# A change to a kernel

A Trainium2 kernel in Tile. Each change is traced through the code before it is run; then its result is given, and at the end why.

## The inputs

From the reference program:

~~~python
D_MODEL = 1024
BATCH = 1
SEQ = 512
DEPTH = 2
CONV_CH = D_MODEL // 2
CONV_GROUPS = 8
CONV_WIDTH = 31
MLA_HEADS = 8
QK_NOPE = 64
QK_ROPE = 32
V_HEAD = 64
Q_LORA = 384
KV_LORA = 256
ROPE_THETA = 10000.0
Q_BLOCK = 128
MIX_WIDTH = CONV_CH + MLA_HEADS * V_HEAD
IN_COLS = 2 * CONV_CH + Q_LORA + KV_LORA + QK_ROPE
POOL_WINDOWS = (2, 4, 8, 16)
POOL_GROUPS = len(POOL_WINDOWS)
POOL_GROUP = D_MODEL // POOL_GROUPS
D_FF = 2816
FFN_CONV = 3
EPS = 1e-6
N_EVEN = (DEPTH + 1) // 2
N_ODD = DEPTH // 2
kernel_name = "hybrid_conv_mla_pool_convffn"
_drawn_inputs = setup_inputs
def setup_inputs(seed: int = 0) -> dict:
    key = jax.random.key(seed)
    ks = iter(jax.random.split(key, 40))
    f32 = jnp.float32
    def nrm(shape, fan_in):
        return jax.random.normal(next(ks), shape, f32) * (fan_in ** -0.5)
    def gain(shape):
        return 1.0 + 0.02 * jax.random.normal(next(ks), shape, f32)
    def bias(shape):
        return 0.02 * jax.random.normal(next(ks), shape, f32)
    x = jax.random.normal(next(ks), (BATCH, SEQ, D_MODEL), f32)
    offsets = jax.random.randint(next(ks), (BATCH, 1), 0, 1024, dtype=jnp.int32)
    positions = offsets + jnp.arange(SEQ, dtype=jnp.int32)[None, :]
    E, O, L = N_EVEN, N_ODD, DEPTH
    return {
        "x": x,
        "positions": positions,
        "norm_mix_e": gain((E, D_MODEL)),
        "w_in": nrm((E, D_MODEL, IN_COLS), D_MODEL),
        "conv_w": nrm((E, CONV_WIDTH, CONV_CH), CONV_WIDTH),
        "conv_b": bias((E, CONV_CH)),
        "conv_ln_g": gain((E, CONV_CH)),
        "conv_ln_b": bias((E, CONV_CH)),
        "q_norm_g": gain((E, Q_LORA)),
        "w_uq": nrm((E, Q_LORA, MLA_HEADS * (QK_NOPE + QK_ROPE)), Q_LORA),
        "kv_norm_g": gain((E, KV_LORA)),
        "w_ukv": nrm((E, KV_LORA, MLA_HEADS * (QK_NOPE + V_HEAD)), KV_LORA),
        "w_out": nrm((E, MIX_WIDTH, D_MODEL), MIX_WIDTH),
        "norm_mix_o": gain((O, D_MODEL)),
        "pool_w": nrm((O, POOL_GROUPS, POOL_GROUP, POOL_GROUP), POOL_GROUP),
        "pool_scale": gain((O, D_MODEL)),
        "norm_ffn": gain((L, D_MODEL)),
        "w_up": nrm((L, D_MODEL, 2 * D_FF), D_MODEL),
        "ffn_conv_w": nrm((L, FFN_CONV, D_FF), FFN_CONV),
        "ffn_conv_b": bias((L, D_FF)),
        "w_down": nrm((L, D_FF, D_MODEL), D_FF),
        "final_norm": gain((D_MODEL,)),
    }
def setup_inputs(seed=0):
    import zlib
    import numpy as np
    out = dict(_drawn_inputs(seed))
    spreads = {}
    factors = {'norm_mix_e': 5.066,
     'conv_b': 15.982,
     'conv_ln_g': 71.815,
     'conv_ln_b': 81.901,
     'q_norm_g': 8.0,
     'kv_norm_g': 8.0,
     'norm_mix_o': 36.251,
     'pool_scale': 41.488,
     'norm_ffn': 13.082,
     'ffn_conv_b': 19.75,
     'final_norm': 20.335}
    for name, (base, spread) in spreads.items():
        noise = np.random.default_rng([zlib.crc32(name.encode()), seed]).standard_normal(out[name].shape)
        drawn = base * np.exp(spread * noise) if base else spread * noise
        out[name] = __import__('jax').numpy.asarray(drawn.astype(out[name].dtype))
    for name, factor in factors.items():
        out[name] = (out[name] * factor).astype(out[name].dtype)
    return out
~~~

## The kernel

This version passes the check below.

~~~python
import math
from contextlib import ExitStack
import concourse.bass as bass
import concourse.tile as tile
from concourse import mybir
from concourse._compat import with_exitstack
F32 = mybir.dt.float32
F32R = mybir.dt.float32r
I32 = mybir.dt.int32
AF = mybir.ActivationFunctionType
ALU = mybir.AluOpType
AX = mybir.AxisListType
P = 128
S = 512
DM = 1024
KD = DM // P
DFF = 2816
NF = DFF // P
HEADS = 8
CW = 31
EPS = 1e-6
SCALE = 1.0 / math.sqrt(96.0)
NEG = -3.0e36
WINDOWS = (2, 4, 8, 16)
BIG = 1.5 * 2.0**23
HUGE = 1.5 * 2.0**34
TURN_LIMIT = 0.4999999
RSQRT_MAGIC = float(0x5F3759DF)
C_NE, C_CB, C_LG, C_LB, C_QG, C_KG, C_NO, C_PS, C_NF, C_FN = 0, 8, 12, 16, 20, 23, 25, 33, 41, 57
C_CW = 65
C_FW = C_CW + CW * 4
C_FB = C_FW + 2 * 3 * NF
N_COL = C_FB + 2 * NF
WARM = 40
PE_TAPS = 16
W_PAD, T_PAD, R_PAD = 48, 80, 184
GLU, LAT, BLK, END = 3, 4, 2, 0
@with_exitstack
def kernel_body(
    ctx: ExitStack,
    tc: tile.TileContext,
    xT: bass.AP,
    pos: bass.AP,
    cols: bass.AP,
    w_in0: bass.AP,
    w_in1: bass.AP,
    w_uq: bass.AP,
    w_ukv: bass.AP,
    w_out: bass.AP,
    pool_w: bass.AP,
    w_up: bass.AP,
    w_down: bass.AP,
    turns: bass.AP,
    squares: bass.AP,
    mask: bass.AP,
    bands: bass.AP,
    out: bass.AP,
):
    nc = tc.nc
    act, dve, pool, pe = nc.scalar, nc.vector, nc.gpsimd, nc.tensor
    p_c = ctx.enter_context(tc.tile_pool(name="consts", bufs=1))
    p_x = ctx.enter_context(tc.tile_pool(name="resid", bufs=KD))
    p_w = ctx.enter_context(tc.tile_pool(name="weights", bufs=3))
    p_t = ctx.enter_context(tc.tile_pool(name="temps", bufs=8))
    p_s = ctx.enter_context(tc.tile_pool(name="small", bufs=16))
    p_d = ctx.enter_context(tc.tile_pool(name="bounce", bufs=1, space=bass.MemoryType.DRAM))
    p_ps = ctx.enter_context(tc.tile_pool(name="psum", bufs=6, space=bass.MemoryType.PSUM))
    count = [0]
    def uid(s):
        count[0] += 1
        return f"{s}{count[0]}"
    def bank():
        return p_ps.tile([P, S], F32, tag="ps", name=uid("ps"))
    def aux(tag="aux"):
        return p_ps.tile([P, S], F32, tag=tag, bufs=1, name=uid(tag))
    def temp():
        return p_t.tile([P, 2 + S], F32, tag="t", name=uid("t"))[:, :S]
    def small(n=4, dt=F32):
        return p_s.tile([P, 8], dt, tag=f"s{dt}", name=uid("s"))[:, :n]
    def split(dst, src):
        i = act.copy(dst[0], src)
        dve.tensor_tensor(dst[1], src, dst[0].bitcast(F32), op=ALU.subtract)
        return i
    def split_scaled(dst, src, scale):
        act.activation(dst[0], src, AF.Copy, scale=scale)
        dve.scalar_tensor_tensor(
            dst[1], src, scale, dst[0].bitcast(F32), op0=ALU.mult, op1=ALU.subtract
        )
    def mm3(ps, a, b, start, stop):
        pe.matmul(ps, a[0], b[0], start=start, stop=False)
        pe.matmul(ps, a[0], b[1], start=False, stop=False)
        pe.matmul(ps, a[1], b[0], start=False, stop=stop)
    def pair(t, lo=0, hi=S):
        if isinstance(t, tuple):
            return t[0][:, lo:hi], t[1][:, lo:hi]
        return t[:, 0, lo:hi], t[:, 1, lo:hi]
    def halves(pl, tag, n, bufs):
        hl = [[pl.tile([P, S], F32R, tag=tag + i, bufs=bufs, name=uid(tag + i)) for _ in range(n)]
              for i in "hl"]
        return list(zip(*hl))
    def part(w, i, n=P):
        return w[0][:, i * n : (i + 1) * n], w[1][:, i * n : (i + 1) * n]
    def rows_of(t, a, b):
        return t[a:b, 0, :], t[a:b, 1, :]
    stream = (
        [(w_in0[k], 512) for k in range(KD)]
        + [(w_in1[m], 1024) for m in (4, 5, 6, 7, 8, 9, 0, 1, 2, 3)]
        + [(w_uq[0], 768), (w_ukv[0], 1024), (w_ukv[1], 1024)]
        + [(w_uq[i], 768) for i in (1, 2, 3)]
        + [(w_out[i], 1024) for i in (0, 1, 2, 4, 5, 6, 3, 7)]
    )
    for l in range(2):
        if l:
            stream += [(pool_w[i], 1024) for i in range(2)]
        stream += [(w_up[2 * NF * l + i], 1024) for i in range(2 * NF)]
        stream += [(w_down[NF * l + i], 1024) for i in range(NF)]
    raws, ready = [], []
    p_w.tile([P, W_PAD], F32, tag="pad", bufs=1, name="w_pad")
    given = [0]
    def fetch():
        src, n = stream[len(raws)]
        raw = p_w.tile([P, 1024], F32, tag="raw", name=uid("raw"))[:, :n]
        nc.sync.dma_start(raw, src)
        raws.append(raw)
    def prepare():
        i = len(ready)
        if i == len(raws):
            fetch()
        n = stream[i][1]
        hi = p_w.tile([P, 1024], F32R, tag="hi", name=uid("hi"))[:, :n]
        lo = p_w.tile([P, 1024], F32R, tag="lo", name=uid("lo"))[:, :n]
        copied = split((hi, lo), raws[i])
        raws[i] = None
        ready.append((hi, lo))
        return copied
    def weights(ahead=1):
        given[0] += 1
        while len(ready) < min(given[0] + ahead, len(stream)):
            prepare()
        w = ready[given[0] - 1]
        ready[given[0] - 1] = None
        return w
    idle = p_c.tile([P, P], mybir.dt.bfloat16, name="idle")
    dve.memset(idle, 0.0)
    p_t.tile([P, T_PAD], F32, tag="pad", bufs=1, name="t_pad")
    misc = p_s.tile([P, 24], F32, tag="misc", bufs=1, name="misc")
    spare, floor, q_scale = misc[:, 0:1], misc[:, 4:8], misc[:, 8:12]
    mv = misc[:, 12:20].rearrange("p (a b) -> p a b", b=2)
    dve.memset(spare, 1.0)
    act.activation(spare, spare, AF.Copy)
    ps = bank()
    for _ in range(WARM):
        pe.matmul(ps[:, :P], idle, idle, start=True, stop=True)
    col = p_c.tile([P, N_COL], F32, name="col")
    nc.sync.dma_start(col[:, :C_CW], cols[:, :C_CW])
    def c(i):
        return col[:, i : i + 1]
    sq = p_c.tile([P, 3, P], F32, name="sq")
    ident, ones, fold_kr = sq[:, 0, :], sq[:, 1, :], sq[:, 2, :]
    causal = p_c.tile([P, S], F32, name="causal")
    held = []
    def behind(i):
        held[:] = [i]
    def rsqrt(v, n=4):
        t, y, w = small(n, I32), small(n), small(n)
        dve.tensor_scalar(t, v.bitcast(I32), 1, None, op0=ALU.logical_shift_right)
        dve.tensor_scalar(
            y.bitcast(I32), t, -1.0, RSQRT_MAGIC, op0=ALU.mult, op1=ALU.add
        )
        for _ in range(3):
            dve.tensor_tensor(w, y, y, op=ALU.mult)
            dve.scalar_tensor_tensor(w, w, -0.5, v, op0=ALU.mult, op1=ALU.mult)
            last = dve.scalar_tensor_tensor(y, w, 1.5, y, op0=ALU.add, op1=ALU.mult)
        behind(last)
        return y
    class Squares:
        def __init__(self, n, engine=None):
            self.n, self.parts, self.engine = n, [], engine or pool
        def add(self, src, last=False):
            t = p_t.tile([P, S], F32, tag="sqr", bufs=3, name=uid("sqr"))
            act.activation(t, src, AF.Square)
            if self.parts and not last:
                self.engine.tensor_tensor(self.parts[0], self.parts[0], t, op=ALU.add)
            else:
                self.parts.append(t)
    def rstd(stats, blocks=range(4), floor=None, keep=None):
        ps = aux()
        nb = len(blocks)
        v = small(nb * len(stats))
        for k, st in enumerate(stats):
            for i, b in enumerate(blocks):
                at = 2 * (nb * k + i)
                for n, t in enumerate(st.parts):
                    pe.matmul(
                        ps[:, at : at + 2], t[:, b * P : (b + 1) * P], ones[:, 0:2],
                        start=n == 0, stop=n == len(st.parts) - 1,
                    )
            cols_of = ps[:, 2 * nb * k : 2 * nb * (k + 1) : 2]
            vk = v[:, nb * k : nb * (k + 1)]
            if floor is None:
                dve.tensor_scalar(vk, cols_of, 1.0 / st.n, EPS, op0=ALU.mult, op1=ALU.add)
            else:
                dve.scalar_tensor_tensor(
                    vk, cols_of, 1.0 / st.n, floor, op0=ALU.mult, op1=ALU.add
                )
        if keep is not None:
            dve.tensor_scalar(keep, v, EPS, None, op0=ALU.mult)
        return rsqrt(v, nb * len(stats))
    def spread_bank(r, blocks=2, tag="aux"):
        ps = aux(tag)
        for i in range(blocks):
            d = p_t.tile([P, P], F32, tag="diag", bufs=3, name=uid("d"))
            dve.tensor_scalar(d, ident, r[:, i : i + 1], None, op0=ALU.mult)
            pe.matmul(ps[:, i * P : (i + 1) * P], ones, d, start=True, stop=True)
        return ps[:, : blocks * P]
    def spread(r, dst):
        act.copy(dst, spread_bank(r, 4))
    def rows_tile():
        return p_t.tile([P, S], F32, tag="rows", bufs=2, name=uid("rows"))
    p_pad = tc.alloc_tile_pool(name="pad", bufs=1, side="right")
    p_pad.tile([P, R_PAD], F32, name="pad")
    p_m = tc.alloc_tile_pool(name="mixer", bufs=1, side="left", reuse_waits="tile")
    p_xg = tc.alloc_tile_pool(name="xg0", bufs=KD, side="right", reuse_waits="tile")
    def xg_tiles(pl):
        return halves(pl, "xg", KD, KD)
    x = []
    xg = xg_tiles(p_xg)
    stat = Squares(DM)
    for k in range(KD):
        xk = p_x.tile([P, S], F32, tag="x", name=uid("x"))
        nc.sync.dma_start(xk, xT[k * P : (k + 1) * P, :])
        x.append(xk)
        fetch()
        if k < 3:
            opened = prepare()
        split_scaled(pair(xg[k]), xk, c(C_NE + k))
    nc.sync.dma_start(sq, squares)
    nc.sync.dma_start(col[:, C_CW:], cols[:, C_CW:])
    pos_i = p_t.tile([P, 64], I32, tag="rope_i", bufs=1, name="pos_i")
    nc.sync.dma_start(pos_i, pos)
    dig = p_t.tile([P, 6], F32, tag="rope_d", bufs=1, name="dig")
    nc.sync.dma_start(dig, turns)
    nc.sync.dma_start(causal, mask)
    ah = p_t.tile([P, 64], F32R, tag="rope_h", bufs=1, name="ah")
    rt = temp().rearrange("p (j t) -> p j t", t=64)
    pr, rd = (
        p_m.tile([P, 2, S], F32, tag="k", bufs=2, name=uid("rope"))
        .rearrange("p a b -> p (a b)")[:, :640].rearrange("p (j t) -> p j t", t=64)
        for _ in range(2)
    )
    ang, al, yt, yc, rr = (rt[:, i, :] for i in range(5))
    trig = rt[:, 5:8, :]
    ctab = [p_m.tile([P, S], F32, name=f"ctab{e}") for e in range(2)]
    ktab = p_m.tile([P, S], F32, tag="q", bufs=3, name="ktab")
    def fold(v, r, m):
        dve.tensor_scalar(r, v, m, -m, op0=ALU.add, op1=ALU.add)
        dve.tensor_tensor(v, v, r, op=ALU.subtract)
    def rotary():
        dve.tensor_copy(yt, pos_i)
        dve.tensor_scalar(ang, yt, dig[:, 0:1], None, op0=ALU.mult)
        dve.tensor_copy(ah, ang)
        dve.tensor_tensor(al, ang, ah.bitcast(F32), op=ALU.subtract)
        for j in range(5):
            d = dig[:, 1 + j : 2 + j]
            dve.tensor_scalar(pr[:, 2 * j, :], ah.bitcast(F32), d, None, op0=ALU.mult)
            dve.tensor_scalar(pr[:, 2 * j + 1, :], al, d, None, op0=ALU.mult)
        fold(pr, rd, HUGE)
        fold(pr, rd, BIG)
        dve.tensor_reduce(yt, pr.rearrange("p j t -> p t j"), axis=AX.X, op=ALU.add)
        fold(yt, rr, BIG)
        dve.tensor_scalar(yc, yt, 0.25, None, op0=ALU.add)
        fold(yc, rr, BIG)
        for v in (yt, yc):
            dve.tensor_scalar(v, v, -TURN_LIMIT, TURN_LIMIT, op0=ALU.max, op1=ALU.min)
        for i, (v, s) in enumerate(((yc, 1.0), (yt, -1.0), (yt, 1.0))):
            act.activation(trig[:, i, :], v, AF.Sin, scale=s * 2.0 * math.pi)
        bounce = p_d.tile([64, S], F32, name="rope_rows")
        for g, i in enumerate((0, 0, 1, 2)):
            nc.sync.dma_start(
                bounce[g * 16 : (g + 1) * 16, :].rearrange("f (b t) -> (f b) t", b=8),
                trig[:, i, :],
            )
        pool.memset(ctab[0][0:64, :], 1.0)
        pool.memset(ctab[1][64:128, :], 1.0)
        nc.sync.dma_start(ctab[0][64:128, :], bounce)
        nc.sync.dma_start(ctab[1][0:64, :], bounce)
        nc.sync.dma_start(ktab[0:64, :], bounce)
        nc.sync.dma_start(ktab[64:128, :], bounce)
    with tc.issue_after(opened.ins):
        for k in range(KD):
            stat.add(x[k])
    acc4 = [bank() for _ in range(4)]
    for k in range(KD):
        w = weights(2)
        for m in range(4):
            mm3(acc4[m], part(w, m), pair(xg[k]), k == 0, k == KD - 1)
        if k == 5:
            r0 = rstd([stat], keep=floor)
    rows0 = rows_tile()
    spread(r0, rows0)
    rotary()
    def project():
        w = weights()
        ps = bank()
        for k in range(KD):
            mm3(ps, part(w, k), pair(xg[k]), k == 0, k == KD - 1)
        return ps
    u, ys, work, pe_work = [], [], [], []
    def conv(m):
        cw = C_CW + CW * m
        side = p_m.tile([P, S], F32, tag="side", bufs=4, name=uid("side"))
        ys.append(side)
        st = {}
        def open_acc():
            st["acc"] = aux("conv")
            act.activation(
                st["acc"], u[m][:, CW - 1 : CW - 1 + S], AF.Identity,
                bias=c(C_CB + m), scale=c(cw + CW - 1),
            )
        def pe_tap(j):
            if j == 0:
                st["acc"] = aux()
            d = p_m.tile([P, P], F32, tag="tapped", bufs=4, name=uid("tap"))
            pool.tensor_scalar(d, ident, c(cw + j), None, op0=ALU.mult)
            pe.matmul(st["acc"], d, u[m][:, j : j + S], start=j == 0, stop=j == PE_TAPS - 1)
        def tap(j):
            while m == 3 and pe_work:
                pe_work.pop(0)()
            if not st:
                open_acc()
            i = dve.scalar_tensor_tensor(
                st["acc"], u[m][:, j : j + S], c(cw + j), st["acc"],
                op0=ALU.mult, op1=ALU.add,
            )
            if held:
                tc.add_manual_dep(
                    i.ins, held.pop().ins.name,
                    mybir.DependencyInfo(
                        mybir.DependencyClass.NoSync, mybir.DependencyReason.DATA
                    ),
                    reason="background",
                )
        def close():
            bias = c(C_CB + m) if m == 3 else 0.0
            act.activation(side, st["acc"], AF.Identity, bias=bias, scale=1.0)
        n_pe = PE_TAPS if m == 3 else 0
        pe_work.extend((lambda j=j: pe_tap(j)) for j in range(n_pe))
        work.extend((lambda j=j: tap(j)) for j in range(n_pe, CW if m == 3 else CW - 1))
        work.append(close)
    def pump(nd, np_=0):
        for _ in range(min(np_, len(pe_work))):
            pe_work.pop(0)()
        for _ in range(min(nd, len(work))):
            work.pop(0)()
    def glu(ps_a, ps_g):
        t = temp()
        dve.tensor_tensor(t, ps_g, rows0, op=ALU.mult)
        s = temp()
        act.activation(s, t, AF.Sigmoid)
        if len(u) == 3:
            act.activation(spare, s[:, 0:1], AF.Exp)
        dve.tensor_tensor(s, s, rows0, op=ALU.mult)
        ut = p_m.tile([P, 640], F32, tag="u", bufs=4, name=uid("u"))[:, : CW - 1 + S]
        pool.memset(ut[:, : CW - 1], 0.0)
        dve.tensor_tensor(ut[:, CW - 1 :], ps_a, s, op=ALU.mult)
        u.append(ut)
        conv(len(u) - 1)
    def s4():
        return p_m.tile([P, 2, S], F32R, tag="s4", bufs=8, name=uid("s4"))
    glu(acc4[0], acc4[1])
    glu(acc4[2], acc4[3])
    def latent(n, gain, width):
        parts, stat = [], Squares(width, dve)
        for m in range(n):
            ps = project()
            parts.append(s4())
            split_scaled(pair(parts[m]), ps, c(gain + m))
            stat.add(ps)
            pump(LAT)
        return parts, stat
    cq, stat_q = latent(3, C_QG, 384)
    ckv, stat_kv = latent(2, C_KG, 256)
    ps = project()
    dve.tensor_tensor(ktab, ktab, rows0, op=ALU.mult)
    kt = temp()
    dve.tensor_tensor(kt, ps, ktab, op=ALU.mult)
    r = rstd([stat_q, stat_kv], floor=floor)
    r_q, r_kv = r[:, 0:4], r[:, 4:8]
    dve.tensor_scalar(q_scale, r_q, SCALE, None, op0=ALU.mult)
    for _ in range(2):
        ps_a = project()
        pump(GLU)
        ps_g = project()
        glu(ps_a, ps_g)
        pump(GLU)
    p_xg.release()
    p_a = tc.alloc_tile_pool(name="attn", bufs=1, side="right", reuse_waits="tile")
    keys = [p_m.tile([P, 2, S], F32, tag="k", bufs=2, name=f"keys{i}") for i in range(2)]
    def keys_of(hp):
        ps = bank()
        for k in range(2):
            mm3(ps, part(wk, k * 4 + hp), pair(ckv[k]), k == 0, k == 1)
        if hp == 0:
            spread(r_kv, rows_kv)
        ks = keys[hp % 2]
        for e in range(2):
            a, b = e * 64, e * 64 + 64
            dve.tensor_tensor(ks[a:b, e, :], ps[a:b, :], rows_kv[a:b, :], op=ALU.mult)
    qs, probs, pts, sums, att = {}, {}, {}, {}, []
    wq = [None]
    def queries(h):
        e = h % 2
        if e == 0:
            wq[0] = weights()
        ps = bank()
        for k in range(3):
            mm3(ps, part(wq[0], e * 3 + k), pair(cq[k]), k == 0, k == 2)
        q = p_m.tile([P, S], F32, tag="q", bufs=3, name=uid("q"))
        dve.tensor_tensor(q, ps, ctab[e], op=ALU.mult)
        qs[h] = q
    def scores(h):
        q, key = qs.pop(h), keys[h // 2 % 2][:, h % 2, :]
        pb = p_a.tile([P, 1280], F32, tag="prob", bufs=3, name=uid("prob"))
        mx, nb, ls = small(), small(), small()
        blocks, at = [], 0
        for i in range(4):
            w = (i + 1) * P
            ps = bank()
            pe.matmul(ps[:, :w], q[:, i * P : (i + 1) * P], key[:, :w], start=True, stop=True)
            p = pb[:, at : at + w]
            at += w
            dve.tensor_tensor_reduce(
                out=p, in0=ps[:, :w], in1=causal[:, S - w :], scale=1.0,
                scalar=-3.0e38, op0=ALU.add, op1=ALU.max, accum_out=mx[:, i : i + 1],
            )
            blocks.append(p)
            if i % 2:
                two = slice(i - 1, i + 1)
                dve.scalar_tensor_tensor(
                    nb[:, two], mx[:, two], -1.0, q_scale[:, two], op0=ALU.mult, op1=ALU.mult
                )
                for n in (i - 1, i):
                    act.activation(
                        blocks[n], blocks[n], AF.Exp, bias=nb[:, n : n + 1],
                        scale=q_scale[:, n : n + 1], accum_out=ls[:, n : n + 1],
                    )
            pump(BLK, i % 2)
        dve.reciprocal(ls, ls)
        for i in range(4):
            act.activation(blocks[i], blocks[i], AF.Copy, scale=ls[:, i : i + 1])
        probs[h] = blocks
        sums[h] = ls[:, 3:4]
    def transposes(h):
        blocks = probs.pop(h)
        pt = p_a.tile([P, 1280], F32, tag="pt", bufs=2, name=uid("pt"))
        at, views = 0, []
        for js in ((0,), (1, 3), (2,)):
            ps = bank()
            n = 0
            for j in js:
                views.append((j, pt[:, at + n : at + n + S - j * P]))
                for i in range(j, 4):
                    pe.transpose(ps[:, n : n + P], blocks[i][:, j * P : (j + 1) * P], ident)
                    n += P
            act.copy(pt[:, at : at + n], ps[:, :n])
            at += n
        pts[h] = [v for _, v in sorted(views, key=lambda v: v[0])]
    def values(h):
        hp, e = h // 2, h % 2
        if e == 0:
            att.append(s4())
        ps = bank()
        for j, pt in enumerate(pts.pop(h)):
            pe.matmul(
                ps[:, j * P :], vals[j][:, hp * P : (hp + 1) * P], pt,
                start=j == 0, stop=j == 3,
            )
        a = e * 64
        split(rows_of(att[hp], a, a + 64), ps[a : a + 64, :])
    rows_kv = rows_tile()
    queries(0)
    queries(1)
    ps = bank()
    pe.matmul(ps, fold_kr, kt, start=True, stop=True)
    for ks in keys:
        act.copy(ks[64:128, 0, :], ps[64:128, :])
        act.copy(ks[0:64, 1, :], ps[0:64, :])
    wk = weights()
    keys_of(0)
    wv = weights()
    vals = []
    for j in range(4):
        ps = bank()
        for k in range(2):
            mm3(ps, pair(ckv[k], j * P, (j + 1) * P), part(wv, k, S), k == 0, k == 1)
        v = p_a.tile([P, S], F32, tag="v", bufs=4, name=uid("v"))
        act.activation(v, ps, AF.Copy, scale=r_kv[:, j : j + 1])
        vals.append(v)
    for h in range(HEADS):
        scores(h)
        if h % 2 == 0 and h + 2 < HEADS:
            keys_of(h // 2 + 1)
        if h >= 1:
            transposes(h - 1)
        if h + 2 < HEADS:
            queries(h + 2)
        if h >= 2:
            values(h - 2)
        pump(END)
    pump(200, 200)
    accs = []
    def half(mp, ts, ks, first, w):
        if first and ks[0] == 0:
            accs.extend((bank(), bank()))
        for k in ks:
            for m in range(2):
                mm3(
                    accs[2 * mp + m], part(w, k * 2 + m), pair(ts[k]),
                    first and k == 0, not first and k == 3,
                )
    last_sum = sums[HEADS - 1]
    values(HEADS - 2)
    w0 = weights()
    half(0, att, (0, 1, 2), True, w0)
    transposes(HEADS - 1)
    act.activation(spare, last_sum, AF.Silu)
    w1 = weights()
    half(1, att, (0, 1, 2), True, w1)
    yts = []
    for i in range(4):
        ps = aux(("aux", "conv")[i % 2])
        for m in range(4):
            pe.transpose(ps[:, m * P : (m + 1) * P], ys[m][:, i * P : (i + 1) * P], ident)
        st = p_s.tile([P, 6], F32, tag="bn", bufs=2, name=uid("bn"))
        dve.bn_stats(out=st, in_=ps)
        dve.bn_aggr(out=mv[:, i, :], in_=st)
        yn = temp()
        act.copy(yn, ps)
        yts.append(yn)
    values(HEADS - 1)
    half(0, att, (3,), True, w0)
    half(1, att, (3,), True, w1)
    v = small()
    dve.tensor_scalar(v, mv[:, :, 1], EPS, None, op0=ALU.add)
    r_ln = rsqrt(v)
    for i in range(4):
        dve.tensor_scalar(
            yts[i], yts[i], mv[:, i, 0:1], r_ln[:, i : i + 1],
            op0=ALU.subtract, op1=ALU.mult,
        )
    us = []
    w2 = weights()
    for m in range(4):
        if m % 2 == 0:
            half(2, att, (m, m + 1), True, w2)
        ps = aux(("aux", "conv")[m % 2])
        for i in range(4):
            pe.transpose(ps[:, i * P : (i + 1) * P], yts[i][:, m * P : (m + 1) * P], ident)
        t = temp()
        act.activation(t, ps, AF.Silu, bias=c(C_LB + m), scale=c(C_LG + m))
        um = s4()
        split(pair(um), t)
        us.append(um)
    p_a.release()
    p_xg = tc.alloc_tile_pool(name="xg1", bufs=KD, side="right", reuse_waits="tile")
    xg = xg_tiles(p_xg)
    stat = Squares(DM)
    def residual(ps, m, gain, scale=None, apart=False):
        if scale is None:
            dve.tensor_tensor(x[m], ps, x[m], op=ALU.add)
        else:
            dve.scalar_tensor_tensor(x[m], ps, scale, x[m], op0=ALU.mult, op1=ALU.add)
        apart = apart and m == KD - 1
        if apart:
            stat.add(x[m], last=True)
        if gain is not None:
            split_scaled(pair(xg[m]), x[m], c(gain + m))
        if not apart:
            stat.add(x[m])
    ws = [weights(0), weights(0), weights(0)]
    for k in range(4):
        for m in range(6):
            mm3(accs[m], part(ws[m // 2], k * 2 + m % 2), pair(us[k]), False, k == 3)
    for m in range(6):
        residual(accs[m], m, C_NF)
    half(3, att, range(4), True, weights())
    half(3, us, range(4), False, weights())
    for m in (6, 7):
        residual(accs[m], m, C_NF)
    p_m.release()
    p_g = tc.alloc_tile_pool(name="gate", bufs=NF, side="left", reuse_waits="tile")
    def gslots(n):
        return halves(p_g, "g", n, NF)
    def up(layer):
        rows = rows_tile()
        fw = C_FW + layer * 3 * NF
        gs, slots = [], gslots(NF)
        def gate(f, pu, pv):
            ut = p_t.tile([P, 2 + S], F32, tag="t", name=uid("t"))
            pool.memset(ut[:, 0:2], 0.0)
            dve.tensor_tensor(ut[:, 2 : 2 + S], pu, rows, op=ALU.mult)
            a = temp()
            act.activation(
                a, ut[:, 2 : 2 + S], AF.Identity,
                bias=c(C_FB + layer * NF + f), scale=c(fw + 2 * NF + f),
            )
            for j in range(2):
                dve.scalar_tensor_tensor(
                    a, ut[:, j : j + S], c(fw + j * NF + f), a, op0=ALU.mult, op1=ALU.add
                )
            act.activation(a, a, AF.Silu)
            b = temp()
            dve.tensor_tensor(b, pv, rows, op=ALU.mult)
            dve.tensor_tensor(b, a, b, op=ALU.mult)
            split(pair(slots[f]), b)
            gs.append(slots[f])
        wu, wv = weights(), weights()
        pu, pv = bank(), bank()
        for k in range(KD):
            mm3(pu, part(wu, k), pair(xg[k]), k == 0, k == KD - 1)
            mm3(pv, part(wv, k), pair(xg[k]), k == 0, k == KD - 1)
        held = [(pu, pv)]
        for f in range(1, NF):
            pu = project()
            if f == 2:
                spread(r, rows)
            pv = project()
            held.append((pu, pv))
            if f == 1:
                r = rstd([stat])
            else:
                while held:
                    gate(len(gs), *held.pop(0))
        return gs
    def down(gs, gain):
        nonlocal stat
        stat = Squares(DM)
        ws = {}
        for m in range(KD):
            if m == KD - 1 and gain is None:
                return last_down(gs, ws)
            ps = bank()
            for f in range(NF):
                n = m * NF + f
                if n % 8 == 0:
                    ws[n // 8] = weights()
                mm3(ps, part(ws[n // 8], n % 8), pair(gs[f]), f == 0, f == NF - 1)
            residual(ps, m, gain, apart=True)
            if gain is None:
                act.activation(x[m], x[m], AF.Copy, scale=c(C_FN + m))
    def last_down(gs, ws):
        m, H = KD - 1, S // 2
        done = p_t.tile([P, S], F32, tag="sqr", bufs=3, name=uid("sqr"))
        stat.parts.append(done)
        def finish(h, rows):
            a, b = h * H, (h + 1) * H
            copy = temp()[:, :H]
            act.copy(copy, rows)
            os = [t for pair_ in gslots(2) for t in pair_]
            for lo, eng, queue in (
                (0, dve, nc.sync), (6, pool, nc.scalar), (2, dve, nc.sync), (4, dve, nc.sync)
            ):
                o = os.pop(0).bitcast(F32).rearrange("p (m t) -> p m t", t=H)
                r = rows if eng is dve else copy
                for k in range(2):
                    eng.tensor_tensor(o[:, k, :], x[lo + k][:, a:b], r, op=ALU.mult)
                queue.dma_start(
                    out[lo * P : (lo + 2) * P, a:b].rearrange("(m p) t -> p m t", p=P), o
                )
        def last_rstd():
            v, y, w = small(2), small(2), small(2)
            for i in range(2):
                ps = (rest[i])[:, 0:2]
                pe.matmul(ps, done[:, (2 + i) * P : (3 + i) * P], ones[:, 0:2], start=False, stop=True)
                dve.tensor_scalar(
                    v[:, i : i + 1], ps[:, 0:1], 1.0 / DM, EPS, op0=ALU.mult, op1=ALU.add
                )
            act.activation(y, v, AF.Sqrt)
            dve.reciprocal(y, y)
            dve.tensor_tensor(w, y, y, op=ALU.mult)
            dve.scalar_tensor_tensor(w, w, -0.5, v, op0=ALU.mult, op1=ALU.mult)
            dve.scalar_tensor_tensor(y, w, 1.5, y, op0=ALU.add, op1=ALU.mult)
            return y
        for h in range(2):
            a, b = h * H, (h + 1) * H
            ps = bank()
            for f in range(NF):
                n = m * NF + f
                if n // 8 not in ws:
                    ws[n // 8] = weights()
                g = pair(gs[f], a, b)
                mm3(ps[:, :H], part(ws[n // 8], n % 8), g, f == 0, f == NF - 1)
                if h and f == 2:
                    r = rstd([stat], (0, 1))
                if h and f == 9:
                    finish(0, spread_bank(r))
                if h and f == 12:
                    rest = [aux(t) for t in ("aux", "conv")]
                    for i in range(2):
                        pe.matmul(
                            rest[i][:, 0:2], stat.parts[0][:, (2 + i) * P : (3 + i) * P],
                            ones[:, 0:2], start=True, stop=False,
                        )
            xm = x[m][:, a:b]
            dve.tensor_tensor(xm, ps[:, :H], xm, op=ALU.add)
            dve.tensor_tensor(done[:, a:b], xm, xm, op=ALU.mult)
            act.activation(xm, xm, AF.Copy, scale=c(C_FN + m))
            if h == 0:
                act.activation(spare, xm[:, 0:1], AF.Sqrt, scale=0.0)
        finish(1, spread_bank(last_rstd()))
    gs = up(0)
    down(gs, C_NO)
    firsts, mids = gslots(2), gslots(2)
    raw = p_w.tile([P, 1024], F32, tag="raw", name="band_raw")
    nc.sync.dma_start(raw, bands[:, 0:1024])
    for i in range(2):
        split(firsts[i], raw[:, i * S : (i + 1) * S])
    for i in range(2):
        raw = p_w.tile([P, 1024], F32, tag="raw", name=uid("band_raw"))[:, :768]
        nc.sync.dma_start(raw, bands[:, 1024 + 768 * i : 1792 + 768 * i])
        for n in range(2):
            act.copy(mids[i][n][:, :384], raw[:, n * 384 : (n + 1) * 384])
    zs, zps, zslots = [], [], gslots(8)
    for h in range(2):
        w = weights()
        for i in range(4):
            ps = aux("conv") if (h, i) == (0, 3) else bank()
            for g in range(2):
                for k in range(2):
                    mm3(
                        ps[:, g * 256 : (g + 1) * 256],
                        pair(xg[4 * h + 2 * g + k], i * P, (i + 1) * P),
                        part(w, 2 * g + k, 256), k == 0, k == 1,
                    )
            zps.append((i, ps))
            if (h, i) == (0, 2):
                r = rstd([stat])
            if (h, i) >= (0, 2):
                while zps:
                    i, ps = zps.pop(0)
                    z = zslots[len(zs)]
                    split_scaled(pair(z), ps, r[:, i : i + 1])
                    zs.append(z)
    stat = Squares(DM)
    p_xg.release()
    p_xg = tc.alloc_tile_pool(name="xg2", bufs=KD, side="right", reuse_waits="tile")
    xg = xg_tiles(p_xg)
    for m in range(KD):
        g, h = m // 2, m // 4
        ps = bank()
        for i in (0, 2, 1, 3):
            z = pair(zs[4 * h + i], (m % 4) * P, (m % 4 + 1) * P)
            q0 = min(i * P, 256)
            o = ps[:, q0 : q0 + 256]
            if i == 0:
                b, b_lo = part(firsts[g // 2], g % 2, 256)
            else:
                b0 = 0 if i == 3 else P
                b = mids[g // 2][g % 2][:, b0 : b0 + 256]
            pe.matmul(o, z[0], b, start=i == 0, stop=False)
            pe.matmul(o, z[1], b, start=False, stop=i == 3)
            if i == 0:
                pe.matmul(o, z[0], b_lo, start=False, stop=False)
        residual(ps, m, C_NF + KD, c(C_PS + m))
    gs = up(1)
    down(gs, None)
    p_xg.release()
    p_pad.release()
    p_g.release()
def layout(inputs):
    import numpy as np
    a = {k: np.asarray(v) for k, v in inputs.items()}
    f32 = np.float32
    def tiles(w, n=1024):
        return np.ascontiguousarray(w.reshape(-1, P, n))
    def by_col(w):
        K, M = w.shape
        return w.reshape(K // P, P, M // P, P).transpose(2, 1, 0, 3)
    o = {}
    o["xT"] = np.ascontiguousarray(a["x"][0].T)
    o["pos"] = np.ascontiguousarray(np.tile(a["positions"].reshape(8, 64), (16, 1)))
    cols = [
        v.reshape(-1, P)
        for v in (
            a["norm_mix_e"], a["conv_b"], a["conv_ln_g"], a["conv_ln_b"], a["q_norm_g"],
            a["kv_norm_g"], a["norm_mix_o"], a["pool_scale"], a["norm_ffn"], a["final_norm"],
            a["conv_w"][0].T.reshape(4, P, CW).transpose(0, 2, 1), a["ffn_conv_w"],
            a["ffn_conv_b"],
        )
    ]
    o["cols"] = np.ascontiguousarray(np.concatenate(cols, 0).T)
    w = a["w_in"][0]
    ag = [w[:, i * P : (i + 1) * P] for i in range(8)]
    o["w_in0"] = tiles(np.concatenate([ag[0], ag[4], ag[1], ag[5]], 1), 512)
    kr = w[:, 1664:1696]
    kr = np.concatenate([kr, kr[:, 16:], kr[:, :16]], 1)
    cq, ckv = w[:, 1024:1408], w[:, 1408:1664]
    rest = np.concatenate([ag[2], ag[6], ag[3], ag[7], cq, ckv, kr, kr], 1)
    o["w_in1"] = tiles(by_col(rest))
    w = a["w_uq"][0].reshape(384, HEADS, 96)
    nope, rope = w[:, :, :64], w[:, :, 64:]
    rope = np.concatenate([rope, rope[:, :, 16:], rope[:, :, :16]], 2)
    w = np.concatenate([nope, rope], 2)
    w[:, 1::2] = np.concatenate([rope, nope], 2)[:, 1::2]
    w = w.reshape(3, P, 4, 2, P).transpose(2, 1, 3, 0, 4)
    o["w_uq"] = tiles(w, 768)
    w = a["w_ukv"][0].reshape(2, P, HEADS, 2, 64).transpose(3, 1, 0, 2, 4)
    o["w_ukv"] = tiles(w)
    w = a["w_out"][0].reshape(2, 4, P, 4, 256).transpose(0, 3, 2, 1, 4)[::-1]
    o["w_out"] = tiles(w)
    w = a["pool_w"][0].reshape(2, 2, 2, P, 256).transpose(0, 3, 1, 2, 4)
    o["pool_w"] = tiles(w)
    ups, downs = [], []
    for l in range(2):
        t = by_col(a["w_up"][l]).reshape(2, NF, P, 1024)
        ups.append(t.transpose(1, 0, 2, 3).reshape(2 * NF, P, 1024))
        t = a["w_down"][l].reshape(NF, P, KD, P).transpose(2, 0, 1, 3)
        t = t.reshape(NF, 8, P, P).transpose(0, 2, 1, 3)
        downs.append(t.reshape(NF, P, 1024))
    o["w_up"] = np.ascontiguousarray(np.concatenate(ups, 0))
    o["w_down"] = np.ascontiguousarray(np.concatenate(downs, 0))
    turns = np.zeros((P, 6), f32)
    freq = 1.0 / (f32(10000.0) ** (np.arange(0, 32, 2, dtype=f32) / f32(32)))
    turns[:, 0] = np.repeat(freq.astype(f32), 8)
    turns[:, 1:] = [float.fromhex(h) for h in (
        "0x1.45ep-3", "0x1.306p-15", "0x1.b9p-28", "0x1.c88p-39", "0x1.529fc2p-54")]
    o["turns"] = turns
    sq = np.zeros((P, 3, P), f32)
    sq[:, 0] = np.eye(P)
    sq[:, 1] = 1.0
    i = np.arange(P)
    sq[:, 2] = (i[:, None] < 64) & (i[:, None] % 32 == i[None, :] % 32)
    o["squares"] = sq
    m = np.zeros((P, S), f32)
    m[:, S - P :] = np.where(i[:, None] >= i[None, :], 0.0, NEG)
    o["mask"] = m
    b = np.zeros((P, 2560), f32)
    for g, w in enumerate(WINDOWS):
        t = np.arange(256)
        inside = (t[None, :] >= i[:, None]) & (t[None, :] < i[:, None] + w)
        eye = t[None, :] == i[:, None]
        b[:, g * 256 : (g + 1) * 256] = inside / np.minimum(t + 1, w)[None, :] - eye
        s = 1024 + g * 384 + P
        b[:, s : s + 256] = inside / w - eye
    o["bands"] = b
    return o
_OUTS = [((DM, S), "float32")]
def kernel(**inputs):
    import numpy as np
    import concourse.bacc as bacc
    from concourse.bass_utils import run_bass_kernel_spmd
    nc = bacc.Bacc("TRN2", target_bir_lowering=False, num_devices=1)
    arrays, args = {}, []
    for name, a in layout(inputs).items():
        arrays[f"in_{name}_dram"] = a
        args.append(
            nc.dram_tensor(
                f"in_{name}_dram", a.shape, mybir.dt.from_np(a.dtype), kind="ExternalInput"
            ).ap()
        )
    for i, (shape, dtype) in enumerate(_OUTS):
        dt = mybir.dt.from_np(np.dtype(dtype))
        args.append(nc.dram_tensor(f"out_{i}_dram", shape, dt, kind="ExternalOutput").ap())
    with tile.TileContext(nc) as tc:
        kernel_body(tc, *args)
    r = run_bass_kernel_spmd(nc, [arrays], core_ids=[0])
    return np.ascontiguousarray(r.results[0]["out_0_dram"].T)[None]
~~~

## The check

Each version is built for the chip and then run in the instruction-level simulator with its race detector on. The run must end, and the outputs must be finite and agree with the reference within bounds. A version can fail by a data race, a semaphore race, a deadlock, NaN or inf, wrong values, a read of memory that it has not written, or a refusal by the build. The simulator fills memory that was never written with NaN and refuses most reads of bytes that still belong to an earlier tile. Tile gives a tile its slot at its first write; tiles of one tag take their slots in the order in which the code first writes them, while other ready work may be reordered; a deadlock over slots is found when the kernel is built. The race detector takes semaphore waits and drains, with what follows from them, as order. Queue order serves between TensorE's matmuls and transposes, except in the row-tile case below; on another engine it does not order a compute instruction's write after an earlier compute instruction's read, whatever the distance. It also counts as data races, when nothing orders them, two engines on one PSUM bank and 32-partition quadrant, reads included; two matmuls from different row tiles of one tiling mode into one bank and quadrant; and two Pool instructions in which different Q7 cores both read or both write the same 16 partitions, the cores being counted from each operand's start partition. A wait on an engine's compute instruction covers its earlier compute instructions. Most reads of SBUF or PSUM bytes last written under another tensor's name are refused, padding included.

## Change 1, to the kernel above

~~~diff
--- before.py
+++ after.py
@@ -33,7 +33,7 @@
 N_COL = C_FB + 2 * NF
 WARM = 40
 PE_TAPS = 16
-W_PAD, T_PAD, R_PAD = 48, 80, 184
+W_PAD, T_PAD, R_PAD = 80, 16, 120
 GLU, LAT, BLK, END = 3, 4, 2, 0
 @with_exitstack
 def kernel_body(
@@ -127,8 +127,8 @@
         if i == len(raws):
             fetch()
         n = stream[i][1]
-        hi = p_w.tile([P, 1024], F32R, tag="hi", name=uid("hi"))[:, :n]
-        lo = p_w.tile([P, 1024], F32R, tag="lo", name=uid("lo"))[:, :n]
+        hi = p_w.tile([P, 1040], F32R, tag="hi", name=uid("hi"))[:, :n]
+        lo = p_w.tile([P, 1040], F32R, tag="lo", name=uid("lo"))[:, :n]
         copied = split((hi, lo), raws[i])
         raws[i] = None
         ready.append((hi, lo))
@@ -298,7 +298,6 @@
             r0 = rstd([stat], keep=floor)
     rows0 = rows_tile()
     spread(r0, rows0)
-    rotary()
     def project():
         w = weights()
         ps = bank()
@@ -379,6 +378,7 @@
             pump(LAT)
         return parts, stat
     cq, stat_q = latent(3, C_QG, 384)
+    rotary()
     ckv, stat_kv = latent(2, C_KG, 256)
     ps = project()
     dve.tensor_tensor(ktab, ktab, rows0, op=ALU.mult)
~~~

### Trace

1. Hunks.
- Pads: `w_pad` 48→80 fp32 columns, `t_pad` 80→16, right-side `pad` 184→120.
- Tags "hi" and "lo" in `p_w` (bufs=3) widen from `[P, 1024]` to `[P, 1040]` F32R, still sliced `[:, :n]`.
- `rotary()` leaves its place after `spread(r0, rows0)`.
- `rotary()` is now called between `latent(3, C_QG, 384)` and `latent(2, C_KG, 256)`. It touches `rt` (tag "t"), `pr`/`rd` (tag "k"), `ah`, `ctab`, `ktab` (tag "q") and `bounce`.

2. Space per partition: `w_pad` grows 128 B. "hi" and "lo" grow 16·4 = 64 B × 6 slots = 384 B. `t_pad` and `pad` each shrink 256 B. The net change is 0 B. No pad tile is written or read.

3. Wider hi/lo. `split` writes `[:, :n]` with n ≤ 1024, and `part` reads within n: k·128 up to 1024, `part(wv, k, S)` up to 1024, `part(w, 3, 256)` up to 1024. Columns 1024..1039 are never read. The row is 4160 B, a multiple of 32, so operands stay element-aligned and dim 0 still steps one row.

4. Tag "t", bufs=8. Does the later first write of `rt` starve a slot? `rt = temp()` is created early, but its slot comes at its first write, `dve.tensor_copy(yt, pos_i)`. New order: `glu` #1 writes t and s, `glu` #2 writes t and s, then `rt`, then `kt`. `latent` and the taps run by `pump(LAT)` take no "t" tile. That is six tiles in eight slots. `glu` #3 brings seven and eight. `glu` #4 needs two freed slots, and the `glu` #1 tiles are free once `dve.tensor_tensor(ut[:, CW - 1 :], ps_a, s, ...)` has run. No cycle forms on this tag.

5. Tag "k", bufs=2. `pr` and `rd` are first written in `rotary`. `keys[0]` and `keys[1]` are first written by `act.copy(ks[64:128, 0, :], ...)` after `queries(1)`. That is still later in code order. Release of `pr` needs `tensor_reduce(yt, pr...)`, and release of `rd` needs the second `fold(pr, rd, BIG)`. By data both depend only on `pos_i` and `dig`, and the slot of `rt` closes in step 4, so the keys get their slots.

6. Tag "q", bufs=3. `ktab` is written by the two DMAs from `bounce`, then q(0) and q(1) follow, which makes three. q(2) needs `ktab` released, and its last reader is `dve.tensor_tensor(kt, ps, ktab, ...)`, earlier in code. This is closed by that line.

7. Who writes before the first read? `ktab` is first read at `dve.tensor_tensor(ktab, ktab, rows0, op=ALU.mult)`, after `latent(2, ...)`. `rotary()` precedes it and fills partitions 0:64 and 64:128. `ctab[e]` is read in `queries`; memset and DMA cover both halves. Inside `rt`, `trig` rows 5..7 are written by the Sin loop before the bounce DMAs. `ah`, `al` and `rd` are written before use. All 64 `bounce` rows are written (g = 0..3, 16 rows each) before the four loads.

8. New neighbours on VectorE. At this point `work` holds taps of conv(0) and conv(1). Three `pump(4)` calls have run taps j = 0..11 of conv(0) into the "conv" PSUM accumulator. `rotary` touches no PSUM, calls no `rsqrt` and leaves `held` alone. The manual edge from `rstd([stat])` is still consumed by tap 0. All two-input VectorE operations in `rotary` start at partition 0.

9. ScalarE. Sin now follows the `latent` Copy/Square work and sits after two Sigmoids. The Trainium skill, "ScalarE: Activation LUTs", warns that a function missing from the active set gives wrong values silently, and states that a compiler pass places a load before every activation needing one. Only the load count changes.

10. Pool neighbours. `pool.memset(ctab[0][0:64, :], 1.0)` and `pool.memset(ctab[1][64:128, :], 1.0)` previously came before `pool.memset(ut[:, : CW - 1], 0.0)` and now come after two of them. Counted from its start partition, the `ctab[1]` memset has cores 0–3 writing partitions 64–127, where the full-width `ut` memsets use cores 4–7. Could they be unordered? They write different tiles, and the same pairing existed in reverse order. Read as overlap of bytes, the rule finds none. Read more widely, `ut` memsets 3 and 4 keep their old relation, and memsets 1 and 2 are followed by VectorE writes and reads of `u[0]`. The printed lines show no shared bytes, but the check names partitions; as the same pairing existed before in reverse order, the risk is likely small.

11. SP queue. The eight rotary DMAs now sit among `fetch()` DMAs and wait on Sin. Sin depends on VectorE work needing only early inputs, while later weight fetches may queue behind. Nothing in `rotary` waits on a weight, so at worst there is a stall.

12. Weighing. Space is neutral and no new bytes are read. Every moved write still precedes its reader, and the slot counts close on "t", "k" and "q". The riskiest new access is the `ktab` read soon after the bounce loads. It is closed by `rotary()` standing before `dve.tensor_tensor(ktab, ktab, rows0, ...)`, with Tile supplying the waits. The version is expected to pass.

Verdict before the run: it passes the check (chance of passing: 85 in 100).

### Result

The version passed the check. It also gave the right result on a Trainium2 chip.

## Why change 1 passed

A near version deadlocked:

~~~text
DeadlockException: Deadlock detected!
Tile hi195_1064 (needed by I-1066, InstTensorCopy from kernel.py::82) is waiting for a slot of tag 'hi1' of pool 'weights' (bufs=1); all of that tag's slots are held by hi155_906.
Tile raw358_1793 (needed by I-1794, InstDMACopy from kernel.py::124) is waiting for a slot of tag 'raw' of pool 'weights' (bufs=3); all of that tag's slots are held by raw194_1062, raw327_1644, raw336_1688.
Tile hi337_1690 (needed by I-1692, InstTensorCopy from kernel.py::82) is waiting for a slot of tag 'hi2' of pool 'weights' (bufs=1); all of that tag's slots are held by hi231_1219.
[cut]
~~~

From that version to this one:

~~~diff
--- before.py
+++ after.py
@@ -34,5 +34,4 @@
 WARM = 40
 PE_TAPS = 16
-OFFSETS = (16, 48, 32)
 W_PAD, T_PAD, R_PAD = 80, 16, 120
 GLU, LAT, BLK, END = 3, 4, 2, 0
@@ -129,10 +128,6 @@
             fetch()
         n = stream[i][1]
-        hi, lo = (
-            p_w.tile([P, 1024], F32R, tag=f"{t}{i % 3}", bufs=1, name=uid(t))[:, :n]
-            for t in ("hi", "lo")
-        )
-        if i < 3:
-            p_w.tile([P, OFFSETS[i]], F32, tag=f"pad{i}", bufs=1, name=f"w_pad{i}")
+        hi = p_w.tile([P, 1040], F32R, tag="hi", name=uid("hi"))[:, :n]
+        lo = p_w.tile([P, 1040], F32R, tag="lo", name=uid("lo"))[:, :n]
         copied = split((hi, lo), raws[i])
         raws[i] = None
~~~

The fragile place is the three slots of tags "hi" and "lo". `wk = weights()` is stream entry 19 and stays live until `keys_of(3)` at h = 4. Meanwhile `queries(2)` prepares entry 22 and `queries(4)` prepares entry 23.

With `tag="hi"` in the `bufs=3` pool, a new tile takes any freed slot. Entry 22 can take the slot of entry 20 (`wv`), free after the `vals` matmuls. Entry 23 can take that of entry 21, free after `queries(3)`. The change widens these tiles and keeps the shared tag.

The near version pins entry i with `tag=f"{t}{i % 3}", bufs=1`. Entries 19 and 22 both land on 'hi1'. Entry 22 then waits for `keys_of(3)`, whose `bank()` is first written after that of `queries(4)`, which reads entry 22. The rule comes from the check's statement: tiles of one tag are first written in code order. The cycle comes from the code.

The message shows hi195_1064 waiting for 'hi1', held by hi155_906; counting the `uid` calls from the `prepare()` in `queries(0)` to the one in `queries(2)` gives the gap of 40 between 155 and 195, so these are entry 22 and `wk`. The waits of raw358_1793 and hi337_1690 follow from it: raw194_1062 is the unsplit raw tile of entry 22, and hi231_1219 is entry 23, first read by `queries(6)`. That build gave no program.

The moved `rotary()` still precedes `dve.tensor_tensor(ktab, ktab, rows0, op=ALU.mult)`, the first read of `ktab`.

The trace in hindsight. Step 11 overstates when it says that nothing in `rotary` waits on a weight: `rt` has tag "t", so its first write now follows those of `glu` #2, which need the `acc4` matmuls over entries 0 to 7. Those entries are fetched earlier, so no cycle forms. Steps 4 to 7 decided it: slots close on "t", "k" and "q", and `rotary()` still writes `ktab` and `ctab` before their readers. Step 2 recounts to 128 + 384 − 256 − 256 = 0.

Step 3 checked only the widths of "hi" and "lo". It never counted their three slots against the long-held `wk`, the place where the near version deadlocked.

Step 10 rested on a guess about how widely the Pool rule reads and on the pairing having existed before. The run settles that the race detector accepts the new memset order, and that the SP stall of step 11 forms no cycle.

To carry over. When a change edits the `tile(...)` lines of a prefetched weight stream, list how long each entry stays live, especially one reused across loop trips like `wk`, and check that each later entry has a slot freed by earlier code. A shared tag lets a long-lived tile be passed, while an `i % 3` tag with `bufs=1` does not.
